# A change to a kernel

A Trainium2 kernel in raw Bass. Each change is traced through the code before it is run; then its result is given, and at the end why.

## The inputs

From the reference program:

~~~python
D_MODEL = 1024
BATCH = 1
SEQ = 1024
DEPTH = 2
GRID_W = 64
RET_HEADS = 4
RET_DK = 128
RET_DV = 128
RET_CHUNK = 128
NA_HEADS = 8
NA_DH = 64
NA_KH = 8
NA_KW = 16
GQA_HEADS = 8
GQA_KV_HEADS = 2
GQA_DH = 64
Q_BLOCK = 128
ROPE_THETA = 10000.0
RMS_EPS = 1e-6
LN_EPS = 1e-5
RET_W = RET_HEADS * RET_DV
NA_W = NA_HEADS * NA_DH
GQA_W = GQA_HEADS * GQA_DH
GQA_KV_W = GQA_KV_HEADS * GQA_DH
IN_SEGMENTS = (
    ("ret_q", RET_HEADS * RET_DK, False),
    ("ret_k", RET_HEADS * RET_DK, False),
    ("ret_v", RET_W, True),
    ("ret_z", RET_W, False),
    ("na_q", NA_W, False),
    ("na_k", NA_W, False),
    ("na_v", NA_W, True),
    ("na_z", NA_W, False),
    ("gqa_q", GQA_W, False),
    ("gqa_k", GQA_KV_W, False),
    ("gqa_v", GQA_KV_W, True),
    ("gqa_z", GQA_W, False),
    ("gate_a", D_MODEL, False),
    ("gate_b", D_MODEL, False),
    ("gate_c", D_MODEL, False),
)
D_IN = sum(s for _, s, _ in IN_SEGMENTS)
def setup_inputs(seed: int = 0) -> dict:
    key = jax.random.key(seed)
    ks = jax.random.split(key, 16)
    beta = (8.0 * DEPTH) ** -0.25
    x = jax.random.normal(ks[0], (BATCH, SEQ, D_MODEL), jnp.float32)
    seg_keys = jax.random.split(ks[1], len(IN_SEGMENTS))
    parts = [_dense(sk, (DEPTH, D_MODEL, size), D_MODEL, beta if is_v else 1.0)
             for sk, (_, size, is_v) in zip(seg_keys, IN_SEGMENTS)]
    w_in = jnp.concatenate(parts, axis=-1)
    eps = 2.0 ** (-5.0 - jnp.arange(RET_HEADS, dtype=jnp.float32))
    theta0 = jnp.log((1.0 - eps) / eps)
    ret_theta_fwd = theta0[None] + 0.1 * jax.random.normal(ks[2], (DEPTH, RET_HEADS), jnp.float32)
    ret_theta_bwd = theta0[None] + 0.1 * jax.random.normal(ks[3], (DEPTH, RET_HEADS), jnp.float32)
    ret_gn_gain = 1.0 + 0.02 * jax.random.normal(ks[4], (DEPTH, RET_W), jnp.float32)
    na_rpb = 0.02 * jax.random.normal(ks[5], (DEPTH, NA_HEADS, 2 * NA_KH - 1, 2 * NA_KW - 1), jnp.float32)
    gqa_q_norm = 1.0 + 0.02 * jax.random.normal(ks[6], (DEPTH, GQA_DH), jnp.float32)
    gqa_k_norm = 1.0 + 0.02 * jax.random.normal(ks[7], (DEPTH, GQA_DH), jnp.float32)
    w_branch_a = _dense(ks[8], (DEPTH, RET_W, D_MODEL), RET_W, beta)
    w_branch_b = _dense(ks[9], (DEPTH, NA_W, D_MODEL), NA_W, beta)
    w_branch_c = _dense(ks[10], (DEPTH, GQA_W, D_MODEL), GQA_W, beta)
    w_out = _dense(ks[11], (DEPTH, D_MODEL, D_MODEL), D_MODEL, beta)
    ln_gain = 1.0 + 0.02 * jax.random.normal(ks[12], (DEPTH, D_MODEL), jnp.float32)
    ln_bias = 0.02 * jax.random.normal(ks[13], (DEPTH, D_MODEL), jnp.float32)
    return {"x": x, "w_in": w_in, "ret_theta_fwd": ret_theta_fwd, "ret_theta_bwd": ret_theta_bwd,
            "ret_gn_gain": ret_gn_gain, "na_rpb": na_rpb, "gqa_q_norm": gqa_q_norm,
            "gqa_k_norm": gqa_k_norm, "w_branch_a": w_branch_a, "w_branch_b": w_branch_b,
            "w_branch_c": w_branch_c, "w_out": w_out, "ln_gain": ln_gain, "ln_bias": ln_bias}
def setup_inputs(seed=0):
    import zlib
    import numpy as np
    out = dict(_drawn_inputs(seed))
    spreads = {}
    factors = {'ret_theta_fwd': 22.408,
     'ret_gn_gain': 21.75,
     'na_rpb': 36.422,
     'gqa_q_norm': 8.0,
     'gqa_k_norm': 8.0,
     'w_branch_b': 8.0,
     'w_branch_c': 8.0}
    for name, (base, spread) in spreads.items():
        noise = np.random.default_rng([zlib.crc32(name.encode()), seed]).standard_normal(out[name].shape)
        drawn = base * np.exp(spread * noise) if base else spread * noise
        out[name] = __import__('jax').numpy.asarray(drawn.astype(out[name].dtype))
    for name, factor in factors.items():
        out[name] = (out[name] * factor).astype(out[name].dtype)
    return out
~~~

## The kernel

This version passes the check below. Parts that the changes do not touch are left out, as marked.

~~~python
import math
from contextlib import ExitStack
import concourse.bass as bass
from concourse import mybir
F32 = mybir.dt.float32
F32R = mybir.dt.float32r
BF16 = mybir.dt.bfloat16
ALU = mybir.AluOpType
ACT = mybir.ActivationFunctionType
AX = mybir.AxisListType
P = 128
BANK = 512
D_MODEL, SEQ, DEPTH = 1024, 1024, 2
NT = SEQ // P
NF = D_MODEL // P
GRID_W, NA_KH, NA_KW, NA_HEADS, DH = 64, 8, 16, 8, 64
RET_HEADS, DK, CHUNK = 4, 128, 128
KV_HEADS = 2
BR = 512
NB = BR // P
RPB_H, RPB_W = 2 * NA_KH - 1, 2 * NA_KW - 1
PAD_W = 2 * GRID_W - 1
REL_ROWS = 14
NEG = -1.0e30
ALPHA = (2.0 * DEPTH) ** 0.25
LN_EPS, RMS_EPS = 1e-5, 1e-6
RING = 4
RAW = 3
# ... lines 29 to 33 left out
BLOCKS = []
# ... lines 35 to 49 left out
for _f in range(2):
    _block(f"out{_f}", "w_out", _f * BANK, BANK, NF, "dve")
INDEX = {b[0]: i for i, b in enumerate(BLOCKS)}
CHUNKS = [(i, k) for i, b in enumerate(BLOCKS) for k in range(b[4])]
FIRST_CHUNK = [sum(b[4] for b in BLOCKS[:i]) for i in range(len(BLOCKS) + 1)]
# ... lines 55 to 62 stand in the diff
    rows = NA_KH + (1 if 2 <= i <= NT - 3 else 0)
    return first * GRID_W, rows * GRID_W, first - 2 * i + NA_KH - 1 - 1
class Steps:
    def __init__(self, eng, sem):
        self.eng, self.sem, self.n = eng, sem, 0
    def done(self, ins):
        self.n += 1
        ins.then_inc(self.sem, 1)
    def wait(self):
# ... lines 72 to 85 stand in the diff
            return ctx.enter_context(nc.sbuf_tensor(name, shape, dt))
        def sem(name):
            return ctx.enter_context(nc.semaphore(name))
        xT_hi = sb("xT_hi", [P, NF, SEQ], F32R)
        xT_lo = sb("xT_lo", [P, NF, SEQ], F32R)
        oT = sb("oT", [P, 2, NB, SEQ], F32R)
        w_hi = sb("w_hi", [P, RING, BANK], F32R)
        w_lo = sb("w_lo", [P, RING, BANK], F32R)
        w_raw = sb("w_raw", [P, RAW, BANK])
        work = sb("work", [P, 3 * NB * SEQ + 9984])
        ident = sb("ident", [P, P])
# ... lines 97 to 100 left out
        def bank(u, n=1):
            return ps[:, u * BANK:(u + n) * BANK]
        LEN = NB * SEQ
        buf_a = work[:, 0:LEN].rearrange("p (c s) -> p c s", c=NB)
# ... lines 105 to 107 left out
        def rest(a, n):
            return work[:, REST + a:REST + a + n]
# ... lines 110 to 127 left out
        stats = take(24)
        moments = take(64)
        rstd = take(80)
        sumsq = take(80)
        half_neg = take(1)
# ... lines 133 to 155 stand in the diff
        yprev_landed = sem("yprev_landed")
        bias_landed = sem("bias_landed")
        bias_made = sem("bias_made")
# ... lines 159 to 185 left out
        kt_full = sem("kt_full")
        kt_read = sem("kt_read")
        xres_landed = sem("xres_landed")
# ... lines 189 to 194 stand in the diff
        act_step = sem("act_step")
# ... lines 196 to 209 stand in the diff
        na_pt_tail = [rest(9344, P), rest(9472, P)]
        band = na_pt[0][:, 0:GRID_W]
        st_f = rest(0, 7 * BANK).rearrange("p (c h e) -> p c h e", c=7, h=RET_HEADS)
        st_all = rest(0, 14 * BANK).rearrange("p (c h e) -> p c h e", c=14, h=RET_HEADS)
        rope_tmp = [rest(0, BANK), rest(BANK, BANK)]
        rope = rest(7168, 1024).rearrange("p (t w d) -> p t w d", t=NT, w=2)
        v_w = [rest(7168 + 1024 * s, 1024).rearrange("p (w h e) -> p w h e", w=2, h=RET_HEADS) for s in range(2)]
# ... lines 217 to 222 left out
        g_p = [rest(0, 1024), rest(1024, 1024)]
        g_pt = [rest(2048, 1024), rest(3072, 1024)]
        q_stage = [rest(4096 + 1024 * s, 1024).rearrange("p (h w d) -> p h w d", h=8, w=2) for s in range(2)]
        k_stage = rest(0, NT * BANK).rearrange("p (t s) -> p t s", t=NT)
        g_tmp = [rest(6656, 640), rest(7296, 640)]
        axial = rest(7936, 512).rearrange("p (t w d) -> p t w d", t=NT, w=2)
        qk_gain = rest(8448, 128)
# ... lines 230 to 235 stand in the diff
        def _(pe):
            def product(b, after_tile=None):
                name, _, _, ncol, kt, _ = BLOCKS[b]
                by_channel = name in ("nq", "nk")
                for k in range(kt):
                    n = FIRST_CHUNK[b] + k
                    pe.wait_ge(w_ready, n + 1)
                    s = n % RING
                    for u in range(8):
                        if k == 0:
                            bank_free(b, u)
                        if by_channel:
                            c, half = u // 2, u % 2
                            tok = slice(half * BANK, (half + 1) * BANK)
                            cols = slice(c * P, (c + 1) * P)
                            dst = bank(u)
                            pe.matmul(dst, w_hi[:, s, cols], xT_hi[:, k, tok], start=k == 0, stop=False)
                            pe.matmul(dst, w_hi[:, s, cols], xT_lo[:, k, tok], start=False, stop=False)
                            mm = pe.matmul(dst, w_lo[:, s, cols], xT_hi[:, k, tok], start=False, stop=k == kt - 1)
                        else:
                            tok = slice(u * P, (u + 1) * P)
                            if name[:2] == "w_":
                                hi, lo = oT[:, 0, k, tok], oT[:, 1, k, tok]
                            else:
                                hi, lo = xT_hi[:, k, tok], xT_lo[:, k, tok]
                            dst = bank(u)[:, 0:ncol]
                            pe.matmul(dst, hi, w_hi[:, s, 0:ncol], start=k == 0, stop=False)
                            pe.matmul(dst, hi, w_lo[:, s, 0:ncol], start=False, stop=False)
                            mm = pe.matmul(dst, lo, w_hi[:, s, 0:ncol], start=False, stop=k == kt - 1)
                        if k == kt - 1:
                            mm.then_inc(bank_full, 1)
                            if after_tile:
                                after_tile(u)
                    if k < kt - 1:
                        mm.then_inc(w_used, 1)
            def banks_read(b):
                if reads_before(b, "act"):
                    pe.wait_ge(read_act, reads_before(b, "act"))
                if reads_before(b, "dve"):
# ... lines 275 to 305 stand in the diff
                turned_at = {}
                def s_step(i):
                    scores(i)
                def t_step(i):
# ... lines 310 to 315 left out
                    for j in range((n + P - 1) // P):
                        w = min(P, n - j * P)
                        mm = pe.transpose(bank(4, 2)[0:w, j * P:(j + 1) * P], probs[:, j * P:j * P + w], ident[:])
# ... lines 319 to 321 left out
                def q_step(qt):
# ... lines 323 to 326 left out
                    for h in range(8):
                        mm = pe.transpose(bank(4, 2)[:, h * P:(h + 1) * P],
# ... lines 329 to 332 left out
                def v_step(i):
# ... lines 334 to 338 left out
                    turned = (na_pt, g_pt)[a][i % 2]
                    n = n_keys(i)
                    steps = (n + P - 1) // P
                    for j in range(steps):
                        w = min(P, n - j * P)
                        probs = na_pt_tail[i % 2][0:w] if w < P else turned[:, j * P:(j + 1) * P]
                        mm = pe.matmul(bank(6 + qt % 2)[:, h * DH:(h + 1) * DH], probs, v_tile(i, j)[0:w],
# ... lines 346 to 395 left out
            def retention():
                for c in range(NT):
# ... lines 398 to 403 left out
                    dst = bank(2 * (c % 2), 2).rearrange("p (h w e) -> p h w e", h=RET_HEADS, w=2)
                    for h in range(RET_HEADS):
                        mm = pe.matmul(dst[:, h], buf_b[:, h, c * P:(c + 1) * P], v_w[c % 2][:, :, h], start=True, stop=True)
                    mm.then_inc(kv_full, 1)
                for c in range(NT):
# ... lines 409 to 415 left out
                    for h in range(RET_HEADS):
                        mm = pe.transpose(bank(1)[:, h * P:(h + 1) * P], buf_a[:, h, c * P:(c + 1) * P], ident[:])
# ... lines 418 to 421 left out
                    for h in range(RET_HEADS):
                        mm = pe.matmul(bank(2)[:, h * P:(h + 1) * P], kT_c[:, h], qT_c[:, h], start=True, stop=True)
# ... lines 424 to 428 left out
                    dst = bank(4, 2).rearrange("p (h w e) -> p h w e", h=RET_HEADS, w=2)
                    for h in range(RET_HEADS):
# ... lines 431 to 434 left out
                        else:
                            pe.matmul(dst[:, h], qT_c[:, h], st_all[:, c - 1:c + 8:8, h], start=True, stop=True)
# ... lines 437 to 439 left out
                    for h in range(RET_HEADS):
                        mm = pe.matmul(bank(6)[:, h * P:(h + 1) * P], sT_c[:, h * P:(h + 1) * P],
                                       buf_c[:, h, c * P:(c + 1) * P], start=True, stop=True)
# ... lines 443 to 451 stand in the diff
                banks_read(INDEX["nv"] + 1)
                attention(0, na_scores, lambda i: na_keys(i // 8)[1],
                          lambda i, j: buf_c[:, (i % 8) // 2, (na_keys(i // 8)[0] // P + j) * P + (i % 2) * DH:
# ... lines 455 to 466 left out
                for t in range(NT):
                    pe.wait_ge(kst_made, t + 1)
                    for g in range(4):
                        mm = pe.transpose(bank(t)[:, g * P:(g + 1) * P], k_stage[:, t, g * P:(g + 1) * P], ident[:])
                    mm.then_inc(kt_full, 1)
                pe.wait_ge(kt_read, NT)
                attention(1, gqa_scores, lambda i: SEQ,
# ... lines 474 to 484 stand in the diff
        def _(act):
            step = Steps(act, act_step)
            def read_block(name, dst, func=ACT.Copy, scale=1.0):
                b = INDEX[name]
                ncol = BLOCKS[b][3]
                for u in range(8):
                    act.wait_ge(bank_full, 8 * b + u + 1)
# ... lines 492 to 504 stand in the diff
                    read_block(z, rows(buf_b), ACT.Silu)
                turn_reads(TURN_O[m], NB, oT[:, 0])
                for f in range(2):
                    b = INDEX[f"{gate}{f}"]
                    for u in range(8):
                        act.wait_ge(bank_full, 8 * b + u + 1)
                        if f == 1:
                            act.wait_ge(y_part, 16 * m + u + 1)
                        act.activation(rowtile(buf_c, u), bank(u), ACT.Sigmoid).then_inc(read_act, 1)
            def attention(a, n_keys):
                sig = attn[a]
                events = [0]
                def exps(i):
                    act.wait_ge(sig["neg_max"], i + 1)
                    if a == 0:
                        src = na_p[i % 2][:, 0:n_keys(i)]
                    else:
                        src = bank(2 * (i % 2), 2)
# ... lines 523 to 536 left out
                for i in range(64):
# ... lines 538 to 542 left out
                    act.activation((na_pt, g_pt)[a][i % 2][:, 0:BANK], bank(4), ACT.Copy).then_inc(sig["pt_act"], 1)
# ... lines 544 to 547 left out
            def decays():
                act.wait_ge(dec_dve, 1)
                step.done(act.activation(scratch8[:, 8:16], scratch8[:, 0:8], ACT.Exp, scale=-1.0))
                step.wait()
                act.activation(scratch8[:, 0:8], scratch8[:, 8:16], ACT.Ln, bias=1.0).then_inc(dec_act, 1)
# ... lines 553 to 563 stand in the diff
                act.wait_ge(y_part, 16)
                read_block("rq", rows(buf_a))
                read_block("rk", rows(buf_b))
                decays()
                read_block("rv", rows(buf_c))
                for c in range(NT):
                    act.wait_ge(kv_full, c + 1)
                    if c >= 1:
                        src = bank(2 * (c % 2), 2).rearrange("p (h w e) -> p h w e", h=RET_HEADS, w=2)
# ... lines 573 to 580 left out
                for c in range(NT):
# ... lines 582 to 585 left out
                    act.activation(qT_c, bank(1).rearrange("p (h i) -> p h i", h=RET_HEADS), ACT.Copy,
                                   scale=DK ** -0.5).then_inc(rt_read, 1)
                    act.wait_ge(ro_full, c + 1)
                    act.activation(rowtile(buf_a, c), bank(6).rearrange("p (h e) -> p h e", h=RET_HEADS),
                                   ACT.Copy).then_inc(ro_copied, 1)
                branch_end(1)
                act.wait_ge(y_part, 32)
                read_block("cq", rows(buf_a))
                read_block("ckv", lambda u: ckv[:, u])
                read_block("cz", rows(buf_c), ACT.Silu)
                for t in range(NT):
                    act.wait_ge(kt_full, t + 1)
                    act.activation(k_stack[:, :, t * P:(t + 1) * P], bank(t).rearrange("p (g s) -> p g s", g=4),
                                   ACT.Copy).then_inc(kt_read, 1)
# ... lines 600 to 618 stand in the diff
                if m == 2:
                    dve.wait_ge(attn[1]["o_norm"], NT)
                for t in range(NT):
                    dve.wait_ge(read_act, zb + t + 1)
                    dve.tensor_tensor(rowtile(buf_a, t), rowtile(buf_a, t), rowtile(buf_c if m == 2 else buf_b, t),
                                      ALU.mult).then_inc(gated, 1)
                turn_reads(TURN_O[m], NB, oT[:, 1], oT[:, 0])
# ... lines 626 to 740 left out
            def retention():
# ... lines 742 to 775 left out
                for c in range(NT):
# ... lines 777 to 782 left out
                    for w in range(2):
                        if (c, w) in ((0, 0), (NT - 1, 1)):
                            continue
                        for h in range(RET_HEADS):
                            o = buf_a[:, h, c * P:(c + 1) * P]
                            k = (1, 3)[w]
                            ins = dve.scalar_tensor_tensor(out=o, in0=src[:, h, w], scalar=decay_w[:, 4 * k + h:4 * k + h + 1],
# ... lines 790 to 818 left out
            def state_f(c):
# ... lines 820 to 827 left out
                else:
                    for h in range(RET_HEADS):
                        ins = dve.scalar_tensor_tensor(out=st_all[:, c, h], in0=st_all[:, c - 1, h],
# ... lines 831 to 835 left out
            def rms_rope(x4, n_heads, t, r, gain, part):
# ... lines 837 to 843 left out
                if part == 0:
                    ins = dve.tensor_tensor(m1_4, x4, r.rearrange("p (c g) -> p c g", g=2).unsqueeze(3)
                                            .to_broadcast([P, c, 2, DH]), ALU.mult)
                elif part == 1:
                    ins = dve.tensor_tensor(m1, m1, gain.unsqueeze(1).to_broadcast([P, n_heads, DH]), ALU.mult)
                elif part == 2:
                    dve.tensor_tensor(m2[:, :, 0:32], m1[:, :, 32:64], sin, ALU.mult)
                    ins = dve.tensor_tensor(m2[:, :, 32:64], m1[:, :, 0:32], sin, ALU.mult)
                elif part == 3:
                    ins = dve.tensor_tensor(m1w, m1w, axial[:, t, 0].unsqueeze(1).to_broadcast([P, 2 * n_heads, 32]),
                                            ALU.mult)
                else:
                    dve.tensor_tensor(x4[:, :, :, 0:32], m1_4[:, :, :, 0:32], m2_4[:, :, :, 0:32], ALU.subtract)
                    ins = dve.tensor_tensor(x4[:, :, :, 32:64], m1_4[:, :, :, 32:64], m2_4[:, :, :, 32:64], ALU.add)
# ... lines 858 to 863 left out
            def gqa_prepare():
# ... lines 865 to 890 left out
                for t in range(NT):
# ... lines 892 to 899 left out
                    for b in range(2):
                        ins = dve.tensor_tensor(st[:, :, 1, b], kk, st[:, :, 0, b], ALU.subtract)
                    ins.then_inc(kst_made, 1)
            def stage_q(qt):
                st = q_stage[qt % 2].rearrange("p (c g) w d -> p c g w d", g=2)
                q = heads64(buf_a, qt)
                for g in range(2):
                    ins = dve.tensor_scalar(st[:, :, g, 0].bitcast(F32R), q[:, :, g], DH ** -0.5, None, ALU.mult)
                step.done(ins)
                step.wait()
                for g in range(2):
# ... lines 911 to 950 stand in the diff
                                            ALU.add))
                step.wait()
                attention(0, na_max, lambda i: na_keys(i // 8)[1], None)
                branch_end(0)
                base = reads_before(INDEX["rq"], "act")
                dve.wait_ge(y_spilled, 32)
                retention_prepare()
                for w, buf in ((0, buf_a), (1, buf_b)):
                    for t in range(NT):
                        dve.wait_ge(read_act, base + 8 * w + t + 1)
# ... lines 961 to 964 left out
                dve.wait_ge(y_spilled, 64)
                gqa_prepare()
# ... lines 967 to 978 stand in the diff
            pool.memset(row_pick[:], 0.0).then_inc(pad_made, 1)
            pool.wait_ge(pad_made, 2)
# ... lines 981 to 983 left out
            step = Steps(pool, pool_step)
            def split(first, last):
# ... lines 986 to 996 stand in the diff
                if k == BLOCKS[b][4] - 1:
                    pool.wait_ge(bank_full, 8 * b + 8)
                else:
                    pool.wait_ge(w_used, n - b + 1)
            def power(dst, src):
                return pool.tensor_tensor(dst, src, half_neg.to_broadcast(list(src.shape)), ALU.pow)
            with pool.Fori(0, DEPTH) as layer:
# ... lines 1004 to 1006 left out
                power(rstd[:, 0:32], rstd[:, 0:32]).then_inc(gn_rstd, 1)
                split(FIRST_CHUNK[INDEX["rz"]] + 4, FIRST_CHUNK[INDEX["ckv"]] + 6)
                pool.wait_ge(ss_made, 1)
                power(rstd[:, 0:64], sumsq[:, 0:64]).then_inc(rms_made, 1)
                split(FIRST_CHUNK[INDEX["ckv"]] + 6, FIRST_CHUNK[INDEX["cz"]] + 4)
                pool.wait_ge(ss_made, 2)
                power(rstd[:, 64:80], sumsq[:, 64:80]).then_inc(rms_made, 1)
                split(FIRST_CHUNK[INDEX["cz"]] + 4, len(CHUNKS))
# ... lines 1015 to 1032 stand in the diff
                sp.dma_start(pad[:, lay, edge_w:edge_w + RPB_W], rpb[lay].rearrange("h j w -> (h j) w")).then_inc(rpb_landed, 16)
            sp.wait_ge(rpb_landed, 32)
            for lay in range(DEPTH):
# ... lines 1036 to 1043 stand in the diff
                    for n in range(loaded[0], min(until, len(CHUNKS))):
                        b, k = CHUNKS[n]
                        _, w, col, ncol, _, _ = BLOCKS[b]
                        if n >= RAW:
                            sp.wait_ge(w_ready, n - RAW + 1)
                        sp.dma_start(w_raw[:, n % RAW, 0:ncol], weights[w][layer, k * P:(k + 1) * P, col:col + ncol])\
                          .then_inc(w_landed[n % RAW], 16)
# ... lines 1051 to 1061 stand in the diff
                        rows = skew[layer, h * RPB_H + 1 - r:h * RPB_H + 1 - r + REL_ROWS,
# ... lines 1063 to 1069 stand in the diff
                        sp.wait_ge(turn_full, TURN_O[m] + NT)
                        sp.wait_ge(gated, 8 * m + 8)
                    else:
                        sp.wait_ge(y_part, 16 * m + 8)
                    sp.dma_start(work[:, LEN:2 * LEN].rearrange("p (t n) -> p t n", t=NT),
                                 ysum_tiles[:, :, f * BANK:(f + 1) * BANK]).then_inc(yprev_landed, 16)
                def spill(m, f):
                    sp.wait_ge(y_part, 16 * m + 8 * f + 8)
# ... lines 1078 to 1098 left out
                load(at("cq") + 3)
                spill(1, 1)
                sp.wait_ge(y_spilled, 64)
                sp.dma_start(rest(7936, 512), c_axial).then_inc(gqa_consts, 16)
                sp.dma_start(qk_gain[:, 0:DH], q_norm[layer].partition_broadcast(P)).then_inc(gqa_consts, 16)
# ... lines 1104 to 1123 stand in the diff
                sp.sem_inc(layer_go, 1)
_INS = ["x", "w_in", "ret_theta_fwd", "ret_theta_bwd", "ret_gn_gain", "na_rpb", "gqa_q_norm", "gqa_k_norm",
        "w_branch_a", "w_branch_b", "w_branch_c", "w_out", "ln_gain", "ln_bias"]
# ... lines 1127 to 1165 left out
~~~

## The check

Each version is built for the chip and then run in the instruction-level simulator with its race detector on. The run must end, and the outputs must be finite and agree with the reference within bounds. A version can fail by a data race, a semaphore race, a deadlock, NaN or inf, wrong values, a read of memory that it has not written, or a refusal by the build. The simulator fills memory that was never written with NaN and refuses most reads of bytes that still belong to an earlier tile. The race detector takes semaphore waits and drains, with what follows from them, as order. Queue order serves between TensorE's matmuls and transposes, except in the row-tile case below; on another engine it does not order a compute instruction's write after an earlier compute instruction's read, whatever the distance. It also counts as data races, when nothing orders them, two engines on one PSUM bank and 32-partition quadrant, reads included; two matmuls from different row tiles of one tiling mode into one bank and quadrant; and two Pool instructions in which different Q7 cores both read or both write the same 16 partitions, the cores being counted from each operand's start partition. A wait on an engine's compute instruction covers its earlier compute instructions. Most reads of SBUF or PSUM bytes last written under another tensor's name are refused, padding included.

## Change 1, to the kernel above

~~~diff
--- before.py
+++ after.py
@@ -55,8 +55,10 @@
 def reads_before(block, reader):
     return 8 * sum(b[5] == reader for b in BLOCKS[:block])
 BRANCH = (("nz", "gb", "w_b"), ("rz", "ga", "w_a"), ("cz", "gc", "w_c"))
-TURN_X, TURN_O, TURN_Y = 0, (8, 16, 24), 32
+TURN_O, TURN_Y, TURN_X = (0, 8, 16), 24, 32
 TURNS = 40
+AFTER_TURN = {"gb0": TURN_O[0], "ga0": TURN_O[1], "gc0": TURN_O[2], "out0": TURN_Y}
+TURN_LAG = 2
 def na_keys(qt):
     i = qt
     first = min(max(2 * i - NA_KH // 2, 0), SEQ // GRID_W - NA_KH)
@@ -72,14 +74,12 @@
         self.eng.wait_ge(self.sem, self.n)
 def hybrid_encoder(nc, x, w_in, theta_f, theta_b, gn_gain, rpb, q_norm, k_norm, w_a, w_b, w_c, w_out,
                    ln_g, ln_b, c_ident, c_rope, c_axial, c_pos, c_edge, c_band, out):
-    xcur = nc.dram_tensor("xcur", (SEQ, D_MODEL), F32, kind="Internal").ap()
     ysum = nc.dram_tensor("ysum", (SEQ, D_MODEL), F32, kind="Internal").ap()
     skew = nc.dram_tensor("skew", (DEPTH, NA_HEADS * RPB_H, GRID_W * PAD_W), F32, kind="Internal").ap()
     weights = {"w_in": w_in, "w_a": w_a, "w_b": w_b, "w_c": w_c, "w_out": w_out}
     x_rows = x[0].rearrange("(t p) d -> t p d", p=P)
     out_rows = out[0].rearrange("(t p) d -> t p d", p=P)
-    xcur_rows = xcur.rearrange("(t p) d -> t p d", p=P)
-    xcur_tiles = xcur.rearrange("(t p) d -> p t d", p=P)
+    out_tiles = out[0].rearrange("(t p) d -> p t d", p=P)
     ysum_tiles = ysum.rearrange("(t p) d -> p t d", p=P)
     with ExitStack() as ctx:
         def sb(name, shape, dt=F32):
@@ -133,23 +133,25 @@
         assert used[0] <= 400
         rest_x = rest(0, NT * D_MODEL).rearrange("p (t d) -> p t d", t=NT)
         x_res = work[:, 0:NT * D_MODEL].rearrange("p (t d) -> p t d", t=NT)
+        out_w = oT[:].rearrange("p w c (b n) -> p w (c b) n", n=BANK)
         lin_c = work[:, 2 * LEN:3 * LEN]
         prep_landed = sem("prep_landed")
         consts_made = sem("consts_made")
         rpb_landed = sem("rpb_landed")
         skew_stored = sem("skew_stored")
         pad_made = sem("pad_made")
-        xcur_copied = sem("xcur_copied")
+        x_copied = sem("x_copied")
         x_landed = [sem(f"x_landed{t}") for t in range(NT)]
+        first_turn = [sem(f"first_turn_{k}") for k in ("full", "hi", "lo")]
+        layer_go = sem("layer_go")
         w_landed = [sem(f"w_landed{s}") for s in range(RAW)]
         w_ready = sem("w_ready")
         w_used = sem("w_used")
         bank_full = sem("bank_full")
         read_act = sem("read_act")
         read_dve = sem("read_dve")
-        turn_full = sem("turn_full")
-        turn_hi = sem("turn_hi")
-        turn_lo = sem("turn_lo")
+        turned = [sem(f"turn_{k}") for k in ("full", "hi", "lo")]
+        turn_full, turn_hi, turn_lo = turned
         gated = sem("gated")
         y_part = sem("y_part")
         y_spilled = sem("y_spilled")
@@ -189,6 +191,8 @@
         lnp_landed = sem("lnp_landed")
         ln_var = sem("ln_var")
         ln_rstd = sem("ln_rstd")
+        ln_shift = sem("ln_shift")
+        ln_unit = sem("ln_unit")
         ln_scaled = sem("ln_scaled")
         ln_done = sem("ln_done")
         x_stored = sem("x_stored")
@@ -196,14 +200,13 @@
         dve_step = sem("dve_step")
         pool_step = sem("pool_step")
         layer_end = sem("layer_end")
-        layer_go = sem("layer_go")
-        per_layer = (x_landed + w_landed + [w_ready, w_used, bank_full, read_act, read_dve, turn_full, turn_hi,
+        per_layer = (w_landed + [w_ready, w_used, bank_full, read_act, read_dve, turn_full, turn_hi,
                      turn_lo, gated, y_part, y_spilled, yprev_landed, bias_landed, bias_made]
                      + [s for d in attn for s in d.values()]
                      + [ret_consts, dec_dve, dec_act, qk_roped, v_weighted, kv_full, kvf_read, kvb_read, states_made,
                         rt_full, rt_read, rs_full, rs_ready, ro_full, ro_copied, rx_read, gn_var, gn_rstd,
                         gain_landed, gqa_consts, ss_made, rms_made, kst_made, kt_full, kt_read, xres_landed,
-                        lnp_landed, ln_var, ln_rstd, ln_scaled, ln_done, x_stored, act_step, dve_step, pool_step, layer_end])
+                        lnp_landed, ln_var, ln_rstd, ln_shift, ln_unit, ln_scaled, ln_done, x_stored, act_step, dve_step, pool_step, layer_end])
         bias_tab = rest(0, NA_HEADS * REL_ROWS * GRID_W).rearrange("p (h j c) -> p h j c", h=NA_HEADS, j=REL_ROWS)
         na_p = [rest(7168, 576), rest(7744, 576)]
         na_pt = [rest(8320, BANK), rest(8832, BANK)]
@@ -230,6 +233,7 @@
         ckv = work[:, LEN:LEN + NT * 256].rearrange("p (t n) -> p t n", t=NT)
         k_stack = oT[:, 0]
         q_stack = [oT[:, 1, b].rearrange("p (h q) -> p h q", h=8) for b in range(2)]
+        ln_stats = rest(0, 12 * NT)
         ln_rows = lin_c[:, 0:2 * D_MODEL].rearrange("p (w d) -> p w d", w=2)
         block = ctx.enter_context(nc.Block())
         @block.tensor
@@ -275,31 +279,59 @@
                     pe.wait_ge(read_dve, reads_before(b, "dve"))
             def bank_free(b, u):
                 name = BLOCKS[b][0]
-                if name in ("nq", "nz", "rz", "gc0", "out0"):
+                if name in ("nq", "nz", "rz"):
+                    return
+                if name in AFTER_TURN:
+                    pe.wait_ge(turn_lo, AFTER_TURN[name] + 5 + u // 2)
                     return
                 prev = BLOCKS[b - 1]
                 which = read_act if prev[5] == "act" else read_dve
                 pe.wait_ge(which, reads_before(b - 1, prev[5]) + u + 1)
-            def turn(first, width, source_ready, source):
+            def turn_tile(t, first, width, dst, source, signals=turned):
+                for f in range(width):
+                    mm = pe.transpose(dst[:, f * P:(f + 1) * P], source(t, f), ident[:])
+                mm.then_inc(signals[0], 1)
+            def turn(first, width, source_ready, source, bank_read=None, signals=turned):
                 for t in range(NT):
                     source_ready(t)
                     if t >= 4:
-                        pe.wait_ge(turn_lo, first + t - 3)
-                    dst = bank(2 * (t % 4), 2)
-                    for f in range(width):
-                        mm = pe.transpose(dst[:, f * P:(f + 1) * P], source(t, f), ident[:])
-                    mm.then_inc(turn_full, 1)
+                        pe.wait_ge(signals[2], first + t - 3)
+                    elif bank_read:
+                        pe.wait_ge(bank_read[0], bank_read[1] + 2 * t + 2)
+                    turn_tile(t, first, width, bank(2 * (t % 4), 2), source, signals)
             def branch_end(m):
                 z, gate, wb = BRANCH[m]
                 if m < 2:
                     product(INDEX[z])
-                    banks_read(INDEX[z] + 1)
-                turn(TURN_O[m], NB, lambda t: pe.wait_ge(gated, 8 * m + t + 1), lambda t, f: buf_a[:, f, t * P:(t + 1) * P])
+                turn(TURN_O[m], NB, lambda t: pe.wait_ge(gated, 8 * m + t + 1), lambda t, f: buf_a[:, f, t * P:(t + 1) * P],
+                     (read_act, reads_before(INDEX[z], "act")) if m < 2 else None)
                 for f in range(2):
-                    if f == 0:
-                        pe.wait_ge(turn_lo, TURN_O[m] + NT)
                     product(INDEX[f"{gate}{f}"])
                     product(INDEX[f"{wb}{f}"])
+            def last_product():
+                b = INDEX["out1"]
+                base = reads_before(b, "dve")
+                for t in range(NT):
+                    pe.wait_ge(read_dve, base - 8 + t + 1 if t < 4 else base + t - 3)
+                    for k in range(NF):
+                        if t == 0:
+                            pe.wait_ge(w_ready, FIRST_CHUNK[b] + k + 1)
+                        hi, lo = xT_hi[:, k, t * P:(t + 1) * P], xT_lo[:, k, t * P:(t + 1) * P]
+                        pe.matmul(bank(t % 4), hi, out_w[:, 0, k], start=k == 0, stop=False)
+                        pe.matmul(bank(t % 4), hi, out_w[:, 1, k], start=False, stop=False)
+                        mm = pe.matmul(bank(t % 4), lo, out_w[:, 0, k], start=False, stop=k == NF - 1)
+                    mm.then_inc(bank_full, 1)
+                    if t >= TURN_LAG:
+                        turn_next_x(t - TURN_LAG)
+                for t in range(NT - TURN_LAG, NT):
+                    turn_next_x(t)
+            def turn_next_x(t):
+                if t == 0:
+                    pe.wait_ge(read_dve, reads_before(INDEX["out1"], "dve"))
+                pe.wait_ge(ln_done, t + 1)
+                if t >= 2:
+                    pe.wait_ge(turn_lo, TURN_X + t - 1)
+                turn_tile(t, TURN_X, NF, bank(4 + 2 * (t % 2), 2), lambda t, f: x_res[:, t, f * P:(f + 1) * P])
             def attention(a, scores, n_keys, v_tile, before_pv):
                 sig = attn[a]
                 events = [0]
@@ -443,9 +475,9 @@
                     mm.then_inc(ro_full, 1)
             pe.wait_ge(prep_landed, 16)
             pe.wait_ge(consts_made, 4)
+            turn(0, NF, lambda t: pe.wait_ge(x_landed[t], 16), lambda t, f: x_res[:, t, f * P:(f + 1) * P], None, first_turn)
+            pe.wait_ge(first_turn[2], NT)
             with pe.Fori(0, DEPTH) as layer:
-                turn(TURN_X, NF, lambda t: pe.wait_ge(x_landed[t], 16), lambda t, f: rest_x[:, t, f * P:(f + 1) * P])
-                pe.wait_ge(turn_lo, NT)
                 product(INDEX["nq"])
                 product(INDEX["nk"])
                 product(INDEX["nv"], start_na)
@@ -474,11 +506,10 @@
                           lambda i, j: ckv[:, j, P + ((i % 8) // 4) * DH:P + ((i % 8) // 4) * DH + DH], None)
                 pe.wait_ge(attn[1]["o_norm"], NT)
                 branch_end(2)
-                banks_read(INDEX["out0"])
-                turn(TURN_Y, NF, lambda t: pe.wait_ge(y_part, 40 + t + 1), lambda t, f: rest_x[:, t, f * P:(f + 1) * P])
-                pe.wait_ge(turn_lo, TURNS)
-                for f in range(2):
-                    product(INDEX[f"out{f}"])
+                turn(TURN_Y, NF, lambda t: pe.wait_ge(y_part, 40 + t + 1), lambda t, f: rest_x[:, t, f * P:(f + 1) * P],
+                     (read_dve, reads_before(INDEX["out0"], "dve") - 8))
+                product(INDEX["out0"])
+                last_product()
                 pe.sem_inc(layer_end, 1)
                 pe.wait_ge(layer_go, layer + 1)
         @block.scalar
@@ -492,13 +523,23 @@
                     act.activation(dst(u), bank(u)[:, 0:ncol], func, scale=scale).then_inc(read_act, 1)
             def rows(buf):
                 return lambda u: rowtile(buf, u)
-            def turn_reads(first, width, dst):
+            def turn_read(t, first, width, dst, src, signals=turned):
+                act.wait_ge(signals[0], first + t + 1)
+                for half in range(width // 4):
+                    ins = act.activation(dst[:, 4 * half:4 * half + 4, t * P:(t + 1) * P],
+                                         src[:, half * BANK:(half + 1) * BANK].rearrange("p (f s) -> p f s", f=4), ACT.Copy)
+                ins.then_inc(signals[1], 1)
+            def turn_reads(first, width, dst, signals=turned):
                 for t in range(NT):
-                    act.wait_ge(turn_full, first + t + 1)
-                    for half in range(width // 4):
-                        ins = act.activation(dst[:, 4 * half:4 * half + 4, t * P:(t + 1) * P],
-                                             bank(2 * (t % 4) + half).rearrange("p (f s) -> p f s", f=4), ACT.Copy)
-                    ins.then_inc(turn_hi, 1)
+                    turn_read(t, first, width, dst, bank(2 * (t % 4), 2), signals)
+            def last_product():
+                for t in range(NT + TURN_LAG):
+                    if t >= TURN_LAG:
+                        turn_read(t - TURN_LAG, TURN_X, NF, xT_hi, bank(4 + 2 * (t % 2), 2))
+                    if t < NT:
+                        act.wait_ge(ln_shift, t + 1)
+                        act.activation(x_res[:, t], x_res[:, t], ACT.Identity, scale=rstd[:, t:t + 1],
+                                       bias=sumsq[:, t:t + 1]).then_inc(ln_unit, 1)
             def branch_end(m):
                 z, gate, wb = BRANCH[m]
                 if m < 2:
@@ -553,11 +594,12 @@
                 act.wait_ge(dec_dve, 2)
                 act.activation(decay_w, decay_arg, ACT.Exp)
                 act.activation(decay_chunk, decay, ACT.Exp, scale=float(CHUNK)).then_inc(dec_act, 1)
+            turn_reads(0, NF, xT_hi, first_turn)
             with act.Fori(0, DEPTH) as layer:
                 step.n = 0
-                turn_reads(TURN_X, NF, xT_hi)
                 read_block("nq", lambda u: buf_a[:, u // 2, (u % 2) * BANK:(u % 2 + 1) * BANK], scale=DH ** -0.5)
                 read_block("nk", lambda u: buf_b[:, u // 2, (u % 2) * BANK:(u % 2 + 1) * BANK])
+                act.wait_ge(skew_stored, 16 * DEPTH)
                 read_block("nv", rows(buf_c))
                 attention(0, lambda i: na_keys(i // 8)[1])
                 branch_end(0)
@@ -600,19 +642,22 @@
                 attention(1, lambda i: SEQ)
                 branch_end(2)
                 turn_reads(TURN_Y, NF, xT_hi)
+                last_product()
                 act.sem_inc(layer_end, 1)
                 act.wait_ge(layer_go, layer + 1)
         @block.vector
         def _(dve):
             step = Steps(dve, dve_step)
-            def turn_reads(first, width, dst, hi):
+            def turn_read(t, first, width, dst, hi, src, signals=turned):
+                dve.wait_ge(signals[1], first + t + 1)
+                for half in range(width // 4):
+                    cols = (slice(None), slice(4 * half, 4 * half + 4), slice(t * P, (t + 1) * P))
+                    ins = dve.tensor_tensor(dst[cols], src[:, half * BANK:(half + 1) * BANK].rearrange("p (f s) -> p f s", f=4),
+                                            hi[cols].bitcast(F32), ALU.subtract)
+                ins.then_inc(signals[2], 1)
+            def turn_reads(first, width, dst, hi, signals=turned):
                 for t in range(NT):
-                    dve.wait_ge(turn_hi, first + t + 1)
-                    for half in range(width // 4):
-                        cols = (slice(None), slice(4 * half, 4 * half + 4), slice(t * P, (t + 1) * P))
-                        ins = dve.tensor_tensor(dst[cols], bank(2 * (t % 4) + half).rearrange("p (f s) -> p f s", f=4),
-                                                hi[cols].bitcast(F32), ALU.subtract)
-                    ins.then_inc(turn_lo, 1)
+                    turn_read(t, first, width, dst, hi, bank(2 * (t % 4), 2), signals)
             def branch_end(m):
                 z, gate, wb = BRANCH[m]
                 zb = reads_before(INDEX[z], "act")
@@ -911,40 +956,44 @@
                     ins = dve.scalar_tensor_tensor(out=st[:, :, g, 1], in0=q[:, :, g], scalar=DH ** -0.5, in1=st[:, :, g, 0],
                                                    op0=ALU.mult, op1=ALU.subtract)
                 ins.then_inc(attn[1]["q_staged"], 1)
-            def out_project():
-                b = INDEX["out0"]
-                dve.wait_ge(xres_landed, 16)
+            def add_residual(t, f):
+                b = INDEX[f"out{f}"]
                 base = reads_before(b, "dve")
-                for f in range(2):
-                    for u in range(8):
-                        dve.wait_ge(bank_full, 8 * (b + f) + u + 1)
-                        r = x_res[:, u, f * BANK:(f + 1) * BANK]
-                        dve.scalar_tensor_tensor(out=r, in0=r, scalar=ALPHA, in1=bank(u), op0=ALU.mult, op1=ALU.add)\
-                           .then_inc(read_dve, 1)
-                        if f == 1:
-                            dve.wait_ge(read_dve, base + 8 + u + 1)
-                            ln_moments(u)
-                            if u >= 1:
-                                ln_apply(u - 1)
-                ln_apply(NT - 1)
-            def ln_moments(t):
-                for f in range(2):
-                    ins = dve.bn_stats(stats[:, 12 * (t % 2) + 6 * f:12 * (t % 2) + 6 * f + 6], x_res[:, t, f * BANK:(f + 1) * BANK])
-                step.done(ins)
-                step.wait()
-                step.done(dve.bn_aggr(moments[:, 2 * t:2 * t + 2], stats[:, 12 * (t % 2):12 * (t % 2) + 12]))
-                step.wait()
-                dve.tensor_scalar(rstd[:, t:t + 1], moments[:, 2 * t + 1:2 * t + 2], LN_EPS, None, ALU.add).then_inc(ln_var, 1)
-            def ln_apply(t):
-                dve.wait_ge(ln_rstd, t + 1)
+                dve.wait_ge(bank_full, 8 * b + t + 1)
+                r = x_res[:, t, f * BANK:(f + 1) * BANK]
+                src = bank(t % 4 if f else t)
+                dve.scalar_tensor_tensor(out=r, in0=r, scalar=ALPHA, in1=src, op0=ALU.mult, op1=ALU.add)\
+                   .then_inc(read_dve, 1)
+                dve.wait_ge(read_dve, base + t + 1)
+                step.done(dve.bn_stats(ln_stats[:, 12 * t + 6 * f:12 * t + 6 * f + 6], r))
+            def last_product():
+                dve.wait_ge(xres_landed, 32)
+                for t in range(NT):
+                    add_residual(t, 0)
                 dve.wait_ge(lnp_landed, 32)
-                r = x_res[:, t]
-                step.done(dve.tensor_scalar(r, r, moments[:, 2 * t:2 * t + 1], rstd[:, t:t + 1], ALU.subtract, ALU.mult))
-                step.wait()
-                dve.tensor_tensor(r, r, ln_rows[:, 0], ALU.mult).then_inc(ln_scaled, 1)
+                for t in range(NT + TURN_LAG):
+                    if t < NT:
+                        add_residual(t, 1)
+                        step.wait()
+                        step.done(dve.bn_aggr(moments[:, 2 * t:2 * t + 2], ln_stats[:, 12 * t:12 * t + 12]))
+                        step.wait()
+                        dve.tensor_scalar(rstd[:, t:t + 1], moments[:, 2 * t + 1:2 * t + 2], LN_EPS, None, ALU.add)\
+                           .then_inc(ln_var, 1)
+                        dve.wait_ge(ln_rstd, t + 1)
+                        dve.scalar_tensor_tensor(out=sumsq[:, t:t + 1], in0=moments[:, 2 * t:2 * t + 1], scalar=-1.0,
+                                                 in1=rstd[:, t:t + 1], op0=ALU.mult, op1=ALU.mult).then_inc(ln_shift, 1)
+                    if t >= TURN_LAG:
+                        turn_read(t - TURN_LAG, TURN_X, NF, xT_lo, xT_hi, bank(4 + 2 * (t % 2), 2))
+                    if t < NT:
+                        dve.wait_ge(ln_unit, t + 1)
+                        dve.tensor_tensor(x_res[:, t], x_res[:, t], ln_rows[:, 0], ALU.mult).then_inc(ln_scaled, 1)
+                        if t == NT - 1:
+                            dve.wait_ge(ln_scaled, NT)
+                            dve.wait_ge(ln_done, NT - 1)
+                            dve.tensor_tensor(x_res[:, t], x_res[:, t], ln_rows[:, 1], ALU.add).then_inc(ln_done, 1)
+            turn_reads(0, NF, xT_lo, xT_hi, first_turn)
             with dve.Fori(0, DEPTH) as layer:
                 step.n = 0
-                turn_reads(TURN_X, NF, xT_lo, xT_hi)
                 dve.wait_ge(bias_landed, 16 * 17)
                 flat = bias_tab.rearrange("p h j c -> p (h j) c")
                 step.done(dve.tensor_tensor(flat, flat, band.unsqueeze(1).to_broadcast([P, NA_HEADS * REL_ROWS, GRID_W]),
@@ -967,12 +1016,12 @@
                 attention(1, gqa_max, lambda i: SEQ, stage_q)
                 branch_end(2)
                 turn_reads(TURN_Y, NF, xT_lo, xT_hi)
-                out_project()
+                last_product()
                 dve.sem_inc(layer_end, 1)
                 dve.wait_ge(layer_go, layer + 1)
         @block.gpsimd
         def _(pool):
-            pad = work[0:NA_HEADS * RPB_H, 0:2 * PAD_W].rearrange("p (l w) -> p l w", l=2)
+            pad = lin_c[0:NA_HEADS * RPB_H, 0:2 * PAD_W].rearrange("p (l w) -> p l w", l=2)
             pool.memset(pad, NEG).then_inc(pad_made, 1)
             pool.memset(half_neg, -0.5).then_inc(consts_made, 1)
             pool.memset(row_neg[:], NEG).then_inc(consts_made, 1)
@@ -986,11 +1035,15 @@
                 for n in range(first, last):
                     s, raw, ncol = n % RING, w_raw[:, n % RAW], BLOCKS[CHUNKS[n][0]][3]
                     pool.wait_ge(w_landed[n % RAW], 16 * (n // RAW + 1))
-                    if n >= RING:
-                        wait_used(n - RING)
-                    step.done(pool.tensor_scalar(w_hi[:, s, 0:ncol], raw[:, 0:ncol], 1.0, 1.0, ALU.mult, ALU.mult))
+                    if n >= FIRST_CHUNK[INDEX["out1"]]:
+                        hi, lo = (out_w[:, w, CHUNKS[n][1]] for w in range(2))
+                    else:
+                        hi, lo = w_hi[:, s, 0:ncol], w_lo[:, s, 0:ncol]
+                        if n >= RING:
+                            wait_used(n - RING)
+                    step.done(pool.tensor_scalar(hi, raw[:, 0:ncol], 1.0, 1.0, ALU.mult, ALU.mult))
                     step.wait()
-                    pool.tensor_tensor(w_lo[:, s, 0:ncol], raw[:, 0:ncol], w_hi[:, s, 0:ncol].bitcast(F32), ALU.subtract)\
+                    pool.tensor_tensor(lo, raw[:, 0:ncol], hi.bitcast(F32), ALU.subtract)\
                         .then_inc(w_ready, 1)
             def wait_used(n):
                 b, k = CHUNKS[n]
@@ -1015,18 +1068,17 @@
                 for t in range(NT):
                     pool.wait_ge(ln_var, t + 1)
                     power(rstd[:, t:t + 1], rstd[:, t:t + 1]).then_inc(ln_rstd, 1)
-                    if t >= 1:
-                        pool.wait_ge(ln_scaled, t)
-                        pool.tensor_tensor(x_res[:, t - 1], x_res[:, t - 1], ln_rows[:, 1], ALU.add).then_inc(ln_done, 1)
-                pool.wait_ge(ln_scaled, NT)
-                pool.tensor_tensor(x_res[:, NT - 1], x_res[:, NT - 1], ln_rows[:, 1], ALU.add).then_inc(ln_done, 1)
+                    if t < NT - 1:
+                        pool.wait_ge(ln_scaled, t + 1)
+                        pool.tensor_tensor(x_res[:, t], x_res[:, t], ln_rows[:, 1], ALU.add).then_inc(ln_done, 1)
                 pool.sem_inc(layer_end, 1)
                 pool.wait_ge(layer_go, layer + 1)
         @block.sync
         def _(sp):
-            sp.dma_start(xcur, x[0]).then_inc(xcur_copied, 16)
             sp.dma_start(ident[:], c_ident).then_inc(prep_landed, 16)
-            pad = work[0:NA_HEADS * RPB_H, 0:2 * PAD_W].rearrange("p (l w) -> p l w", l=2)
+            for t in range(NT):
+                sp.dma_start(x_res[:, t], x_rows[t]).then_inc(x_landed[t], 16)
+            pad = lin_c[0:NA_HEADS * RPB_H, 0:2 * PAD_W].rearrange("p (l w) -> p l w", l=2)
             sp.wait_ge(pad_made, 1)
             edge_w = (PAD_W - RPB_W) // 2
             for lay in range(DEPTH):
@@ -1036,8 +1088,7 @@
                 sp.dma_start(skew[lay].rearrange("r (q w) -> r q w", w=PAD_W),
                              pad[:, lay].unsqueeze(1).to_broadcast([NA_HEADS * RPB_H, GRID_W, PAD_W]))\
                   .then_inc(skew_stored, 16)
-            sp.wait_ge(skew_stored, 32)
-            sp.wait_ge(xcur_copied, 16)
+            sp.dma_start(out[0], x[0]).then_inc(x_copied, 16)
             with sp.Fori(0, DEPTH) as layer:
                 loaded = [0]
                 def load(until):
@@ -1051,11 +1102,8 @@
                     loaded[0] = max(loaded[0], min(until, len(CHUNKS)))
                 def at(name):
                     return FIRST_CHUNK[INDEX[name]]
-                load(RAW)
-                for t in range(NT):
-                    sp.dma_start(rest_x[:, t], xcur_rows[t]).then_inc(x_landed[t], 16)
-                load(4)
-                sp.wait_ge(turn_lo, NT)
+                load(RING + RAW)
+                sp.wait_ge(skew_stored, 16 * DEPTH)
                 sp.dma_start(band, c_band).then_inc(bias_landed, 16)
                 for h in range(NA_HEADS):
                     for r in range(2):
@@ -1063,7 +1111,7 @@
                                     GRID_W - 1:GRID_W - 1 + GRID_W * (PAD_W - 1)]
                         sp.dma_start(bias_tab[64 * r:64 * r + 64, h],
                                      rows.rearrange("j (q c) -> q j c", c=PAD_W - 1)[:, :, 0:GRID_W]).then_inc(bias_landed, 16)
-                    load(4 + h)
+                    load(RING + RAW + h)
                 load(at("gb0") + 4)
                 def yprev_load(m, f):
                     if f == 0:
@@ -1104,20 +1152,20 @@
                 sp.dma_start(qk_gain[:, DH:2 * DH], k_norm[layer].partition_broadcast(P)).then_inc(gqa_consts, 16)
                 load(at("gc0") + 2)
                 yprev_load(2, 0)
+                sp.wait_ge(x_copied, 16)
+                sp.dma_start(x_res[:, 0:NT // 2], out_tiles[:, 0:NT // 2]).then_inc(xres_landed, 16)
                 load(at("gc1") + 3)
                 yprev_load(2, 1)
                 load(at("out0") + 3)
                 sp.wait_ge(y_part, 48)
-                sp.dma_start(x_res, xcur_tiles).then_inc(xres_landed, 16)
+                sp.dma_start(x_res[:, NT // 2:NT], out_tiles[:, NT // 2:NT]).then_inc(xres_landed, 16)
                 sp.dma_start(ln_rows[:, 0], ln_g[layer].partition_broadcast(P)).then_inc(lnp_landed, 16)
                 sp.dma_start(ln_rows[:, 1], ln_b[layer].partition_broadcast(P)).then_inc(lnp_landed, 16)
                 load(len(CHUNKS))
-                sp.wait_ge(xres_landed, 16)
                 for t in range(NT):
                     sp.wait_ge(ln_done, t + 1)
-                    sp.dma_start(xcur_rows[t], x_res[:, t]).then_inc(x_stored, 16)
                     sp.dma_start(out_rows[t], x_res[:, t]).then_inc(x_stored, 16)
-                sp.wait_ge(x_stored, 32 * NT)
+                sp.wait_ge(x_stored, 16 * NT)
                 sp.wait_ge(layer_end, 4)
                 for s in per_layer:
                     sp.sem_clear(s)
~~~

### Trace

1. The diff in order.
 - Turn constants: O=(0,8,16), Y=24, X=32; `AFTER_TURN`, `TURN_LAG`.
 - `xcur` becomes `out`.
 - `out_w` is a view of `oT`.
 - Semaphores: `first_turn`, `x_copied`, `ln_shift`, `ln_unit`; `x_landed` leaves `per_layer`.
 - `ln_stats` is in `rest(0, 96)`.
 - PE: `bank_free`, `turn`, `branch_end`, `last_product`, `turn_next_x`; the first turn moves ahead of the loop.
 - Act and dve: matching turn reads, and a normalisation split over act, dve and pool.
 - Pool: `pad` moves to `lin_c`; out1 chunks go to `out_w`; the last gain-bias add moves to dve.
 - SP: x goes into `x_res` first, `out` is seeded from x, the residual arrives in two halves, one store per tile.

2. Does `pad` meet the early x loads? `x_res` is `work[0:8192]` and `lin_c` is `work[8192:12288]`, so they are disjoint. The next writer shown for `buf_c` is act's "nv" read, behind `act.wait_ge(skew_stored, 16 * DEPTH)`, so the skew DMAs have read `pad`. SP waits for the same value before the skew loads. Closed.

3. Does nq overwrite `x_res` too early? Act writes `buf_a` after `bank_full` of nq, which PE raises after all first-turn transposes. A wait on a PE matmul covers PE's earlier matmuls and transposes. PE also waits `first_turn[2]` for 8 before nq. In layer 1 the stores are behind `x_stored` 128, then `layer_go`.

4. Is the early release of banks by `turn_lo` sound? Tiles 4..7 are the last in bank pairs 0/1..6/7. For u=0 the wait is first+5 (tile 4 read), for u=3 first+6, for u=7 first+8. Each bank is covered. For out0 the operand is also the turned tile u: u=5 needs 6 and waits 7; u=7 needs 8 and waits 8. For w_b0 the whole gate product precedes, so `oT` is full.
 Entry into a turn after z: tile t<4 waits `reads_before(z)+2t+2`, so banks 2t and 2t+1 are read, odd ones included. The fourth wait reaches +8. For TURN_Y, `reads_before(out0,"dve")-8` is the start of the w_c1 reads, so the same arithmetic holds. Branch 2 has `o_norm` before its turn.

5. Is `out_w` written while w_c still reads `oT`? The last out0 chunk is k=7; its split calls `wait_used(n-4)`, that is out0 k=3. PE reaches that only after the w_c1 product, so all `oT` reads are over before the first out1 split. Shape: [P,2,4,1024] becomes [P,2,8,512], dtype F32R, the same tensor name. PE waits `w_ready` per k on its first tile. `last_product` raises no `w_used`, and no split waits on an out1 slot. Closed.

6. Do the out1 banks collide? t=0 waits base-8+1 (out0 bank 0 read); t=4 waits base+1 (out1 tile 0 read); t=7 waits base+4. `turn_next_x(0)` waits for all out0 reads, so banks 4..7 are free; t=2 waits `turn_lo` 33, tile 0 done in bank 4; t=7 waits 38, tile 5 done in bank 6. `xT_hi` tile t is overwritten only after its transpose, which follows out1 tile t on PE.

7. Can the pipeline lock? At t=2 dve reads residual 2, sends `ln_var`, gets `ln_rstd` from pool, and raises `ln_shift` before waiting for `turn_hi` of tile 0. Pool has finished `ln_done` 1 after `ln_scaled` 1, raised at dve t=0. PE transposes tile 0 after out1 tile 2, act reads it, dve follows; act then runs `ln_unit` 3. A middle trip t=5: PE needs base+2, given at dve t=1; `turn_next_x(3)` needs tile 1 lo, given at dve t=3. At t=7 pool only does the power; dve waits `ln_scaled` 8 and `ln_done` 7, then raises 8. The two increments sources of `ln_done` are thereby ordered. Trips 8 and 9 drain tiles 6 and 7. No cycle.

8. Are the data of the normalisation ordered? `read_dve` is awaited before `bn_stats`; `step.wait()` stands before and after `bn_aggr`; `ln_rstd` before the product into `sumsq`. Act takes x, scale and bias after `ln_shift`, which carries pool's write through dve's wait. The Trainium skill gives an ACTIVATE as func(scale*in+bias) with per-partition pointers, so the operands are legal. `ln_stats` overlies `rest_x`, but out0's `bank_full` follows the transposes that read it.

9. Is the residual loaded too soon? The first half, `work[0:4096]`, goes after `yprev_load(2, 0)`, whose `turn_full` 24 means that PE has read `buf_a`. The lines 626 to 740 of dve are partly hidden; the printed gate and sum buffers are `buf_c`, `buf_b` and `rest_x`. The second half follows `y_part` 48. Dve waits for both, 32. `x_copied` orders the seed of `out` against the first read and the later stores; layer 1 reads after `x_stored`.

10. Which completion at the layer's end has no direct wait? Dve's last two `turn_lo` increments (39, 40): PE's last wait is 38. Then come `dve.sem_inc(layer_end, 1)`, SP's `layer_end` wait, the clears, and in layer 1 PE's reads of `xT_lo`. The Trainium skill warns that an increment on a sequencer-only instruction can fire while the prior engine instruction is in flight. Against that, the check states that a wait on an engine's compute instruction covers its earlier compute instructions; if `sem_inc` counts as such, `layer_end` at 4 covers the final subtract. The code shown does not say which class it is. Between the subtract and PE's first read of `xT_lo` also lie SP's many clears. This stays the one open risk, as a clear against an increment or a read of `xT_lo`.

11. Other counts close, and no operand is illegal. The riskiest access is PE's layer-1 read of `xT_lo` tile 7, closed only by `sp.wait_ge(layer_end, 4)` together with `layer_go`. Taking the check's rule on earlier instructions as covering it, the forecast is a pass, with a semaphore race as the main alternative.

Verdict before the run: it passes the check (chance of passing: 64 in 100).

### Result

The version failed with a semaphore race.

~~~text
SemaphoreRace: SP (I-13961) clears semaphore 128:turn_lo from 40 to 0 but is not ordered after these increments of it, which may then land after it:
  DVE (I-11849) (incremented it to 39)
  DVE (I-11852) (incremented it to 40)
~~~

## Trying a fix

Step 10 found it: SP clears `turn_lo` from 40 to 0 while DVE's increments to 39 and 40 have no waiter. PE stops at 38, and `layer_end` does not cover them. SP itself must wait for `TURNS`, which orders clears and `layer_go` alike.

~~~diff
--- before.py
+++ after.py
@@ -1167,4 +1167,5 @@
                     sp.dma_start(out_rows[t], x_res[:, t]).then_inc(x_stored, 16)
                 sp.wait_ge(x_stored, 16 * NT)
+                sp.wait_ge(turn_lo, TURNS)
                 sp.wait_ge(layer_end, 4)
                 for s in per_layer:
~~~

SP's clear now follows both increments, and `layer_go` carries the final writes of `xT_lo` to PE's next product. The count is reachable: each layer raises `turn_lo` 24, 8 and 8 times, and the last turn needs nothing from SP after its loads. `w_used` is covered through the later `bank_full`; the `ln_` semaphores are each waited for to their end or followed by a waited instruction. A data race that the first message hid remains the main risk. Chance of passing: 85 in 100.

The patched version passed the check.

The run confirms that the wait closes the `turn_lo` race and that no hidden fault stops the check; the patched version was not run on a chip. The patch cures the fault; the added wait stands after all of SP's loads and stores of the layer. "SP itself must wait for `TURNS`" is too narrow: a wait on PE or DVE ahead of its own `sem_inc(layer_end, 1)` would order the clear as well.

## Why change 1 failed

The deciding rule is on the Trainium skill's PSUM page: semaphore operations are sequencer instructions, which wait for earlier instructions only to be dispatched, not completed. Before the change, PE's `pe.wait_ge(turn_lo, TURNS)` ahead of the out products awaited the full count in each layer.

By the same page a chip is exposed too: a late increment would leave `turn_lo` above 0 and let the next layer's bank waits pass early. How often that would happen is not run.

The trace in hindsight. Step 10 found the place and the right numbers, and kept it as the one open risk. Step 11 then closed it wrongly, by assuming that `sp.wait_ge(layer_end, 4)` covers the last subtract because a wait on an engine's compute instruction covers its earlier compute instructions. But `dve.sem_inc(layer_end, 1)` is not an engine instruction; the PSUM page lists semaphore operations as sequencer-only, so the class that step 10 left open was settled there. Step 10's remark on the many clears is about time, not order.

No step listed the removed `pe.wait_ge(turn_lo, TURNS)`. Comparing it with the new maximum on PE would have shown that the change itself took away the only wait for the full count.

Step 11 makes the same error for `xT_lo` tile 7: `layer_end` with `layer_go` does not order that read, nor the one of tile 6. In the patched version SP's wait orders both. The arithmetic of steps 4 to 7 holds on recount.

To carry over. When a change moves the last use of a semaphore that is cleared per loop trip, compare its final count with the highest value anyone still awaits. An increment above that value is safe only where something else orders it before the clear, such as a wait on a later instruction of the same engine, as `bank_full` does for `w_used`; a `sem_inc` that follows on the incrementing engine, with no covering wait or drain ahead of it there, does not stand for completion of its earlier instructions.
